# A change to a kernel

A Trainium2 kernel in raw Bass. Each change is traced through the code before it is run; then its result is given, and at the end why.

## The inputs

From the reference program:

~~~python
D_MODEL = 1024
BATCH = 1
SEQ = 512
DEPTH = 1
CHUNK = 64
EPS = 1e-6
ROPE_THETA = 10000.0
NEG_INF = -1e30
ATT_HEADS = 8
ATT_KV_HEADS = 2
ATT_HEAD_DIM = D_MODEL // ATT_HEADS
WINDOW = 128
WINDOW_CHUNKS = WINDOW // CHUNK
RET_HEADS = D_MODEL // 256
RET_QK_DIM = 256
RET_V_DIM = 512
PEER_HEADS = 8
N_KEYS = 128
N_EXPERTS = N_KEYS * N_KEYS
PEER_QUERY_DIM = 256
PEER_TOPK = 16
PEER_TOKEN_BLOCK = 128
PLE_DIM = 256
ATT_Q_W = ATT_HEADS * ATT_HEAD_DIM
ATT_KV_W = ATT_KV_HEADS * ATT_HEAD_DIM
RET_QK_W = RET_HEADS * RET_QK_DIM
RET_V_W = RET_HEADS * RET_V_DIM
IN_SPLITS = (ATT_Q_W, ATT_KV_W, ATT_KV_W, RET_QK_W, RET_QK_W, RET_V_W, RET_V_W, D_MODEL, D_MODEL)
IN_W = sum(IN_SPLITS)
kernel_name = "hybrid_swa_retention_peer_block"
_drawn_inputs = setup_inputs
def setup_inputs(seed: int = 0) -> dict:
    key = jax.random.key(seed)
    ks = jax.random.split(key, 20)
    f32 = jnp.float32
    nrm = lambda k, shape, scale: jax.random.normal(k, shape, f32) * scale
    gain = lambda k, shape: 1.0 + 0.02 * jax.random.normal(k, shape, f32)
    return {
        "x": nrm(ks[0], (BATCH, SEQ, D_MODEL), 1.0),
        "p": nrm(ks[1], (DEPTH, BATCH, SEQ, PLE_DIM), 1.0),
        "mix_norm": gain(ks[2], (DEPTH, D_MODEL)),
        "w_in": nrm(ks[3], (DEPTH, D_MODEL, IN_W), D_MODEL ** -0.5),
        "attn_sinks": nrm(ks[4], (DEPTH, ATT_HEADS), 1.0),
        "w_o_att": nrm(ks[5], (DEPTH, ATT_Q_W, D_MODEL), ATT_Q_W ** -0.5),
        "w_o_ret": nrm(ks[6], (DEPTH, RET_V_W, D_MODEL), RET_V_W ** -0.5),
        "w_out": nrm(ks[7], (DEPTH, D_MODEL, D_MODEL), D_MODEL ** -0.5),
        "ffn_norm": gain(ks[8], (DEPTH, D_MODEL)),
        "w_peer_query": nrm(ks[9], (DEPTH, D_MODEL, PEER_HEADS * PEER_QUERY_DIM), D_MODEL ** -0.5),
        "peer_sub_keys": nrm(ks[10], (DEPTH, 2, N_KEYS, PEER_QUERY_DIM // 2), (PEER_QUERY_DIM // 2) ** -0.5),
        "peer_down": nrm(ks[11], (DEPTH, N_EXPERTS, D_MODEL), D_MODEL ** -0.5),
        "peer_up": nrm(ks[12], (DEPTH, N_EXPERTS, D_MODEL), PEER_HEADS ** -0.5),
        "ple_norm": gain(ks[13], (DEPTH, D_MODEL)),
        "w_ple_gate": nrm(ks[14], (DEPTH, D_MODEL, D_MODEL), D_MODEL ** -0.5),
        "w_ple_proj": nrm(ks[15], (DEPTH, PLE_DIM, D_MODEL), PLE_DIM ** -0.5),
        "final_norm": gain(ks[16], (D_MODEL,)),
    }
def setup_inputs(seed=0):
    import zlib
    import numpy as np
    out = dict(_drawn_inputs(seed))
    spreads = {}
    factors = {'attn_sinks': 8.0, 'ple_norm': 38.508, 'final_norm': 8.173}
    for name, (base, spread) in spreads.items():
        noise = np.random.default_rng([zlib.crc32(name.encode()), seed]).standard_normal(out[name].shape)
        drawn = base * np.exp(spread * noise) if base else spread * noise
        out[name] = __import__('jax').numpy.asarray(drawn.astype(out[name].dtype))
    for name, factor in factors.items():
        out[name] = (out[name] * factor).astype(out[name].dtype)
    return out
~~~

## The kernel

This version passes the check below. Parts that the changes do not touch are left out, as marked.

~~~python
from contextlib import ExitStack
import numpy as np
import concourse.bass as bass
from concourse import mybir
F32 = mybir.dt.float32
F32R = mybir.dt.float32r
# ... lines 7 to 13 stand in the diff
PH, NKEY, TOPK = 8, 128, 16
PLE = 256
NEG = -1e30
P = 128
KT = D // P
TT = S // P
# ... lines 20 to 54 left out
UNIT = {k: n for n, k in enumerate(UNITS)}
DN0, UP0 = UNIT[("dn", 0)], UNIT[("up", 0)]
LEAD = 5
# ... lines 58 to 81 left out
for _k in OUT:
    if _k[0] in ("rv", "rg"):
        LAST_UNIT[_k] = UNIT[(_k[0], 4 * _k[1] + 3)]
    elif _k[0] == "wor":
        LAST_UNIT[_k] = UNIT[("wor", 4 * _k[1] + _k[2] // 2)]
    elif _k[0] == "av":
        LAST_UNIT[_k] = UNIT[("av", 1)]
    elif _k[0] == "pp":
# ... lines 90 to 93 left out
for _k, _n in OUT.items():
    if _k[0] in ("rv", "rg"):
        _units = range(LAST_UNIT[_k] - 3, LAST_UNIT[_k] + 1)
    elif _k[0] == "av":
# ... lines 98 to 102 left out
S_AT = [sum(S - P * i for i in range(j)) for j in range(TT)]
SMALL = 3 * P + 4 * KT + AH + 2 * NKEY + 32
SCRATCH = 15104
HALVES = (slice(0, S // 2), slice(S // 2, S))
TD = S - P
TDT = TD // P
NX = 16
TZ = TD - NX
TG = 32
NTG = TD // TG
# ... lines 113 to 144 stand in the diff
    return False, s if s < NMAIN else s - NX
def up_unit_of(n):
    return 15 * n // 16
FETCH_DOWN, FETCH_UP, ADD_UP_AT = {}, {}, {}
for _s, _u in enumerate(FETCH_AT):
    FETCH_DOWN.setdefault(DN0 + _u, []).append(_s)
for _n in range(NPAIR):
    FETCH_UP.setdefault(UP0 + LEAD + up_unit_of(_n), []).append(_n)
    ADD_UP_AT.setdefault(up_unit_of(_n) + AXPY_LAG, []).append(_n)
def block_program(nc, xT_d, w_d, small_d, rope_r_d, decay_d, rope_a_d, mask_d, pT_d, down_d, up_d, out_d):
    gate_d = nc.dram_tensor("gate_scratch", (NTG, P, NKEY * TG), F32, kind="Internal").ap()
    act_d = nc.dram_tensor("act_scratch", (NKEY // 2, P, 2 * TD), F32, kind="Internal").ap()
    x_d = nc.dram_tensor("x_scratch", (P, KT, S), F32, kind="Internal").ap()
    with ExitStack() as ctx:
        def sb(name, shape, dt=F32):
            return ctx.enter_context(nc.sbuf_tensor(name, shape, dt))
        def sem(name):
            return ctx.enter_context(nc.semaphore(name))
# ... lines 163 to 168 left out
        b_hi = sb("b_hi", [P, KT, S], F32R)
        b_lo = sb("b_lo", [P, KT, S], F32R)
        small = sb("small", [P, SMALL])
        ident, ones = small[:, 0:128], small[:, 128:256]
        iota = small[:, 256:384]
# ... lines 174 to 180 left out
        def cut(at, n):
            assert at + n <= SCRATCH, (at, n)
            return scr[:, at:at + n]
        def cut3(at, a, b):
            return cut(at, a * b).rearrange("p (a b) -> p a b", a=a)
        yacc = cut3(0, KT, S)
        tile2 = cut3(4096, 2, S)
        prod = cut(5120, S)
        sq = cut3(8704, 2, S)
        rrms = cut(10752, S)
        ssum = cut(11264, S)
# ... lines 192 to 196 left out
        r_v_hi, r_v_lo = b_hi[:, TT:, :], b_lo[:, TT:, :]
        r_prod = cut(9728, S)
        r_g = cut3(11776, TT, RDV)
        r_s_hi, r_s_lo = (b[:, 0:TT, :].rearrange("p a n -> p (a n)") for b in (b_hi, b_lo))
# ... lines 201 to 206 left out
        a_s = cut(8704, 2048).rearrange("p (b t k) -> p b t k", b=2, t=TT)
        a_pT = cut(10752, 1024).rearrange("p (t b q) -> p t b q", t=TT, b=2)
        rope_a = cut3(13824, 2, S)
        mask = cut(12800, 1024).rearrange("p (t k) -> p t k", t=TT)
        k_swap, q_swap = cut3(9728, 2, S), cut3(11776, 2, S)
# ... lines 212 to 224 stand in the diff
        expert_of = cut(14592, NPAIR).bitcast(U32)
        dots, gate_sparse, act_sparse = cut(14720, NPAIR), cut(14848, NPAIR), cut(14976, NPAIR)
        u_ring = xT.rearrange("p k t -> p (k t)").rearrange("p (r n) -> p r n", r=U_SLOTS)
        v_ring = cut3(6912, V_SLOTS, D)
        def v_slot(n):
            return v_ring[:, n % V_SLOTS, :]
        gsum = misc[:, 72:104]
# ... lines 232 to 246 stand in the diff
        gates = [x[:, 0:JQ * TD].rearrange("p (g j t) -> p g j t", g=NTG, j=JQ) for x in halves]
        acts = [x[:, JQ * TD:2 * JQ * TD].rearrange("p (j t) -> p j t", j=JQ) for x in halves]
        wgt = cut3(16 * TD, 2, TD)
        pT = cut3(10240, 2, S)
        y_tok = cut3(0, TT, D)
        pproj = [cut(at, S) for at in (*range(5632, 8704, S), *range(9728, 10752, S))]
        final = cut3(0, KT, S)
        bank = ctx.enter_context(nc.psum_tensor("bank", [P, 8, 512], F32))
# ... lines 255 to 287 left out
        max_ready, exp_ready, p_ready = sem("max_ready"), sem("exp_ready"), sem("p_ready")
        pt_done, pT_ready, pv_done = sem("pt_done"), sem("pT_ready"), sem("pv_done")
        qp_ready = sem("qp_ready")
# ... lines 291 to 297 stand in the diff
        ident_ready = sem("ident_ready")
        extra_ready, extra_dotted, extra_gelu = sem("extra_ready"), sem("extra_dotted"), sem("extra_gelu")
        filled, copies_ready = sem("filled"), sem("copies_ready")
        htok_done, expert_ready, dot_done = sem("htok_done"), sem("expert_ready"), sem("dot_done")
        u_landed = [sem(f"u_landed{i}") for i in range(U_SLOTS)]
        v_landed = [sem(f"v_landed{i}") for i in range(V_SLOTS)]
        keysT_ready, dots_gelu, act_sparse_ready = sem("keysT_ready"), sem("dots_gelu"), sem("act_sparse_ready")
# ... lines 305 to 308 left out
        gate_landed = [sem(f"gate_landed{i}") for i in range(3)]
# ... lines 310 to 315 left out
        dve_step = sem("dve_step")
        block = ctx.enter_context(nc.Block())
        w_rounds = w_d[0:NU // RAW * RAW].rearrange("(r s) p n -> s r p n", s=RAW)
        gate_quads = gate_d.rearrange("g p (i b n) -> b i p g n", b=2, n=JQ * TG)
        act_quads = act_d.rearrange("(i b a) p n -> b i p a n", b=2, a=2)
        gate_pairs = gate_d.rearrange("(i b) p n -> b i p n", b=2)
        act_pairs = act_d.rearrange("(i a) p n -> a i p n", a=STEP // 2)
# ... lines 323 to 331 stand in the diff
        YT_BANKS = (6, 7, 2, 3, 4, 5, 6, 7)
        def proj_bank(key):
            if key in ASIDE:
# ... lines 335 to 340 left out
        def wait_used(eng, u):
# ... lines 342 to 344 left out
            elif kind == "up":
# ... lines 346 to 370 left out
        def _(pool):
# ... lines 372 to 379 left out
            for u in range(first * RING, NU):
                pool.wait_ge(hi_done, u + 1)
                lower(u % RING).then_inc(lo_done, 1)
                for r in FETCH_DOWN.get(u, ()):
# ... lines 384 to 390 left out
                    elif n % TOPK == 0:
                        pool.wait_ge(expert_ready, n // TOPK + 1)
# ... lines 393 to 398 left out
                for n in FETCH_UP.get(u, ()):
                    if n == 0:
                        for b in range(2):
                            pool.wait_ge(gate_written[b], 16 * (NTG // 2))
# ... lines 403 to 409 left out
        def _(sc):
            ahead = [0]
            tiles = [0]
            def upper(u, u_mod):
# ... lines 414 to 417 left out
                nc.scalar.activation(w_hi[:, u_mod, :], raw[:, s, :], ACT.Copy).then_inc(hi_done, 1)
# ... lines 419 to 436 left out
            def swap_halves(r, dst):
                z = tile2[:, (tiles[0] - 1) % 2, :]
                for half in range(2):
                    at = slice(64 * half, 64 * half + 64)
                    other = slice(64 - 64 * half, 128 - 64 * half)
                    sc.dma_start(dst[at, r % 2, :], z[other]).then_inc(swapped[r % 2], 16)
# ... lines 443 to 455 left out
            def norm_upper(r, k):
                sc.wait_ge(normed_ready, KT * r + k + 1)
                nc.scalar.activation(h_hi[:, k, :], normed[:, k % 2, :], ACT.Copy).then_inc(h_hi_ready, 1)
# ... lines 459 to 475 left out
            def transposed_upper(i, cs):
                for c in cs:
                    sc.wait_ge(tr_done, 4 * i + c + 1)
                    nc.scalar.activation(b_hi[:, c, :], bank[:, 6 + c % 2, :], ACT.Copy).then_inc(b_hi_ready, 1)
            for i in range(RH):
# ... lines 481 to 488 left out
                for t in range(TT):
# ... lines 490 to 492 left out
                    nc.scalar.activation(r_v_hi[:, t, :], src, ACT.Copy).then_inc(rv_hi_ready, 1)
# ... lines 494 to 506 left out
            for t in range(TT):
                src = output(("av", t))
                nc.scalar.activation(a_v[:, t, :], src[:, 0:AKV * ADH], ACT.Copy).then_inc(av_ready, 1)
# ... lines 510 to 517 left out
            for i in range(AH + 4):
# ... lines 519 to 530 left out
                if 0 <= i - 3 < AH:
# ... lines 532 to 535 left out
                    nc.scalar.activation(a_pT.rearrange("p t b q -> p (t b q)"),
                                         bank[:, 5:7, :].rearrange("p a b -> p (a b)"), ACT.Copy).then_inc(pT_ready, 1)
                if 0 <= i - 4 < AH:
# ... lines 539 to 542 left out
                    nc.scalar.activation(b_hi[:, h, :], bank[:, 7, :], ACT.Copy).then_inc(b_hi_ready, 1)
            nc.scalar.activation(ident_r[:, :], ident, ACT.Copy).then_inc(ident_ready, 1)
            for m in range(1, KT):
                to_tile(("ga", m), ACT.Sigmoid)
            for m in range(KT):
                sc.wait_ge(yacc_ready, RH * KT + m + 1)
                nc.scalar.activation(h_hi[:, m, :], merged(m), ACT.Copy).then_inc(h_hi_ready, 1)
# ... lines 550 to 556 left out
            def key_scores(m):
# ... lines 558 to 560 left out
                nc.scalar.activation(s12[:, m % 8].rearrange("p t k -> p (t k)"), bank[:, 2 + m % 2, :],
                                     ACT.Copy).then_inc(s12_ready, 1)
# ... lines 563 to 573 left out
            for m in range(RAW_Q, 2 * PH):
                src = output(("pq", m))
                sc.wait_ge(ks_done, m - 1)
                nc.scalar.activation(tile2[:, m % 2, :], src, ACT.Copy).then_inc(qp_ready, 1)
# ... lines 578 to 580 left out
            key_scores(2 * PH - 1)
            run_ahead(DN0 + LEAD - 1)
            def gelu(i, c):
                e = STEP * i + c
                u = DN0 + LEAD + e
                if isinstance(i, int) and i == 0:
                    upper(u, u % RING)
                else:
                    sc.wait_ge(z_done, e - (RING - LEAD - 1))
                    upper(u, (DN0 + LEAD + c) % RING)
                sc.wait_ge(z_done, e + 1)
                if c % 2 == 0 and not (isinstance(i, int) and STEP * i + c < 4):
                    sc.wait_ge(act_written[c // 2 % 2], 32 * i + 16 * (c // 4))
                nc.scalar.activation(act[:, c % 4, 0:TZ], bank[:, c % 2, 0:TZ], ACT.Gelu_apprx_tanh).then_inc(act_ready, 1)
# ... lines 595 to 598 left out
            def stage_gates(j, q):
                b, t = q // (TG // 4), 4 * (q % (TG // 4))
                if t == 0 and not (isinstance(j, int) and j == 0):
                    sc.wait_ge(gate_written[b], 16 * j)
                sc.wait_ge(oh_used, 16 * j + (q + 1))
                nc.scalar.activation(stage[:, b, :, t:t + 4].rearrange("p j t -> p t j"), scattered(q),
                                     ACT.Copy).then_inc(stage_ready, 1)
            def store_gates(j, b):
                sc.wait_ge(stage_ready, 16 * j + 8 * (b + 1))
                sc.dma_start(gate_pairs[b][j], stage[:, b].rearrange("p j t -> p (j t)")).then_inc(gate_written[b], 16)
# ... lines 609 to 617 stand in the diff
            def gate_turn(j):
                for c in range(STEP):
                    stage_gates(j, 2 * c)
                    gelu(j + (FIRST_Z + 1), c)
                    stage_gates(j, 2 * c + 1)
                    if c == 1 and not (isinstance(j, int) and j == 0):
# ... lines 624 to 628 left out
            with sc.Fori(1, FIRST_Z) as i:
                gelu_turn(i)
            for c in range(STEP):
                if c < 2:
                    copies, h = ((copies_hi, h_hi), (copies_lo, h_lo))[c]
                    nc.scalar.activation(copies.rearrange("p k (g t) -> p k g t", t=NX),
                                         h[:, :, TZ:TD].unsqueeze(2).to_broadcast([P, KT, P // NX, NX]),
                                         ACT.Copy).then_inc(copies_ready, 1)
                if c == EXP_AT:
                    sc.wait_ge(top_ready, 1)
                    nc.scalar.activation(gate_s.rearrange("p t n -> p (t n)"), gate_s.rearrange("p t n -> p (t n)"),
                                         ACT.Exp).then_inc(gexp_ready, 1)
                if c == SELECT_AT:
# ... lines 642 to 647 stand in the diff
            for j in range(1, TOK_AT[0] + 1):
                gate_turn(j)
            sc.wait_ge(extra_dotted, 1)
            nc.scalar.activation(act_extra, dots_extra, ACT.Gelu_apprx_tanh).then_inc(extra_gelu, 1)
            with sc.Fori(TOK_AT[0] + 1, NTG // 2) as j:
                gate_turn(j)
            store_gates(NTG // 2 - 1, 1)
            sc.wait_ge(p_landed, 16)
            sc.wait_ge(oh_used, TD // 4)
            for k in range(2):
                nc.scalar.activation(b_hi[:, 6 + k, :], pT[:, k, :], ACT.Copy).then_inc(p_hi_ready, 1)
            def weight_upper(e, c):
                sc.wait_ge(wgt_ready, e + 1)
                if not isinstance(e, int) or e >= 4:
                    sc.wait_ge(up_done, e - 3)
                nc.scalar.activation(b_hi[:, c % 4, 0:TD], wgt[:, c % 2, :], ACT.Copy).then_inc(wgt_hi_ready, 1)
            def up_turn(i):
                last = i == NKEY // STEP - 1
                for c in range(STEP):
                    e = STEP * i + c
                    upper(UP0 + LEAD + e, (UP0 + LEAD + e) % RING)
                    if not last or c + AHEAD < STEP:
                        weight_upper(e + AHEAD, (c + AHEAD) % STEP)
                    if c % JQ == JQ - 1 and e // JQ + 3 < NKEY // JQ:
                        sc.wait_ge(wgt_ready, e + 1)
                        read_back(e // JQ + 3)
            for c in range(STEP):
                if c == STEP - 1:
# ... lines 676 to 684 stand in the diff
            nc.scalar.activation(dots, dots, ACT.Gelu_apprx_tanh).then_inc(dots_gelu, 1)
            read_back(2)
            for i in range(NKEY // STEP - 1):
                up_turn(i)
            sc.wait_ge(wgt_ready, NKEY - STEP)
            sc.dma_start(xT[:, :, :], x_d).then_inc(x_back, 16)
            up_turn(NKEY // STEP - 1)
            ahead[0] = UP0 + NKEY + LEAD
            def evict(t, b, at):
                nc.scalar.activation(y_tok[:, t, at], bank[:, b, :], ACT.Copy).then_inc(y_act_ready, 1)
            sc.wait_ge(wgt_ready, NKEY)
            sc.wait_ge(axpy_done, NPAIR)
            evict(TDT, 4, slice(0, 512))
            for t in range(TDT):
                if t < TDT - 1:
                    sc.wait_ge(up_tile_done, t + 1)
                else:
                    sc.wait_ge(up_done, NKEY)
                evict(t, UP_BANKS[t][0], slice(0, 512))
            def embed(m):
                src = output(("pp", m))
                nc.scalar.activation(pproj[m], src, ACT.Copy).then_inc(pproj_ready, 1)
# ... lines 707 to 735 left out
        def _(pe):
# ... lines 737 to 805 left out
            def retention_out(i):
                pe.wait_ge(b_ready, 4 * (i + 1))
                for m in range(KT):
                    columns(("wor", i, m), b_hi, b_lo, kt=4, u=UNIT[("wor", 4 * i + m // 2)],
                            at=P * (m % 2), width=2 * P)
# ... lines 811 to 920 left out
            for m in range(2 * PH):
# ... lines 922 to 926 left out
                if m == RAW_Q:
                    pe.wait_ge(ident_ready, 1)
                    token_rows(lambda h, k: h[:, k, TD:S])
# ... lines 930 to 933 left out
            key_scores(2 * PH - 1)
            def down(i, c, halfway=None):
                e = STEP * i + c
                pe.wait_ge(lo_done, e + (DN0 + 1))
                if isinstance(i, int) and i == 0 and c < 2:
# ... lines 939 to 942 left out
                for k in range(KT):
                    if k == KT // 2 and halfway is not None:
                        halfway()
                    ins = mm3(bank[:, c % 2, 0:TZ], w_hi[:, s, P * k:P * k + P], w_lo[:, s, P * k:P * k + P],
                              h_hi[:, k, 0:TZ], h_lo[:, k, 0:TZ], k == 0, k == KT - 1)
                ins.then_inc(z_done, 1)
            def down_turn(i):
                for c in range(STEP):
                    down(i, c)
            def scatter(j, q):
                pe.wait_ge(oh_ready, 16 * j + (q + 1))
# ... lines 954 to 962 stand in the diff
                for c in range(STEP):
                    down(j + (FIRST_Z + 1), c, halfway=lambda: scatter(j, 2 * c))
                    scatter(j, 2 * c + 1)
                    if isinstance(j, int) and (j, c) == REP_AT:
                        pe.wait_ge(dot_done, NMAIN)
                        pe.wait_ge(copies_ready, 2)
                        token_rows(lambda h, k: (copies_hi if h is h_hi else copies_lo)[:, k, :])
                    if isinstance(j, int) and (j, c) == TOK_AT:
                        pe.wait_ge(dot_done, NMAIN + NX)
                        token_rows(lambda h, k: h[:, k, TD:S])
            down_turn(0)
            with pe.Fori(1, FIRST_Z) as i:
                down_turn(i)
            for c in range(SELECT_AT):
                down(FIRST_Z, c)
            pe.wait_ge(s12_ready, 2 * PH)
            pe.wait_ge(sel_ready, 1)
            for t in range(TDT):
                for a in range(2):
                    nc.tensor.transpose(bank[:, 2 + a, P * t:P * t + P], sel_s[:, t, a, :], ident)
                ins = nc.tensor.transpose(bank[:, 6, P * t:P * t + P], gate_s[:, t, :], ident)
            ins.then_inc(selT_done, 1)
            for c in range(SELECT_AT, STEP):
                down(FIRST_Z, c)
            for j in range(TOK_AT[0] + 1):
                scatter_turn(j)
            with pe.Fori(TOK_AT[0] + 1, NTG // 2) as j:
                scatter_turn(j)
            down_turn(NKEY // STEP - 1)
            pe.wait_ge(stage_ready, TD // 4)
            def up(i, c):
# ... lines 994 to 997 left out
                last = isinstance(i, int) and i > 0 and c == STEP - 1
                s = (UP0 + c) % RING
                for t in range(TDT):
                    a = slice(P * t, P * t + P)
                    for n, b in enumerate(UP_BANKS[t]):
                        if first and b == 0:
                            pe.wait_ge(act_ready, NKEY)
# ... lines 1005 to 1035 left out
            last = UNIT[("pg", KT - 1)]
            pe.wait_ge(lo_done, last + 1)
# ... lines 1038 to 1046 left out
        def _(ve):
            steps = [0]
            tiles = [0]
            def step(ins):
                steps[0] += 1
                ins.then_inc(dve_step, 1)
                ve.wait_ge(dve_step, steps[0])
            counts = {}
            def mark(ins, signal):
                counts[signal.name] = counts.get(signal.name, 0) + 1
                ins.then_inc(signal, 1)
                ve.wait_ge(signal, counts[signal.name])
            tt, ts, stt = nc.vector.tensor_tensor, nc.vector.tensor_scalar, nc.vector.scalar_tensor_tensor
            done = [0]
            def dot():
# ... lines 1062 to 1064 left out
                if r in (0, NMAIN, NMAIN + NX):
                    ve.wait_ge(htok_done, 1 + (r >= NMAIN) + (r >= NMAIN + NX))
                ve.wait_ge(u_landed[r % U_SLOTS], 16 * (r // U_SLOTS + 1))
                row = u_ring[:, r % U_SLOTS, :]
# ... lines 1069 to 1074 left out
            def together(instructions, more=False):
                for ins in instructions:
                    steps[0] += 1
                    ins().then_inc(dve_step, 1)
                if more:
                    dot()
                ve.wait_ge(dve_step, steps[0])
            def gained_lower(r, k, lo, hi):
                ve.wait_ge(u_hi_ready, KT * r + k + 1)
                stt(out=lo[:, k, :], in0=xT[:, k, :], scalar=gains[:, r, k:k + 1], in1=hi[:, k, :].bitcast(F32),
                    op0=ALU.mult, op1=ALU.subtract).then_inc(u_ready, 1)
            def add_square(r, k):
                if k > 0:
# ... lines 1088 to 1091 left out
                    tt(ssum if k == KT - 1 else total, total, sq[:, k % 2, :], ALU.add).then_inc(sq_used, 1)
# ... lines 1093 to 1177 left out
            for i in range(RH):
# ... lines 1179 to 1192 left out
                for j in range(TT):
                    ve.wait_ge(rs_done, TT * i + j + 1)
                    n = S - P * j
                    at = slice(S_AT[j], S_AT[j] + n)
# ... lines 1197 to 1269 left out
            for m in range(KT):
                key = ("out", m)
                wait_output(ve, key)
                mark(tt(xT[:, m, :], proj_bank(key), xT[:, m, :], ALU.add), x_ready)
                ve.sem_inc(free_of(key), 1)
                if m > 0:
                    gained_lower(1, m - 1, b_lo, b_hi)
                    add_square(1, m - 1)
            gained_lower(1, KT - 1, b_lo, b_hi)
            add_square(1, KT - 1)
            def scaled_query(m):
# ... lines 1281 to 1284 left out
                mark(tt(tile2[:, m % 2, :], proj_bank(key), rrms, ALU.mult), qp_ready)
                ve.sem_inc(free_of(key), 1)
            norm_scale(1)
            nc.vector.memset(act[:, :, TZ:TD], 1.0).then_inc(filled, 1)
            scaled_query(0)
            step(nc.vector.tensor_copy(iota_p, iota))
            norm(1, {2: lambda: scaled_query(1), 6: lambda: scaled_query(2)})
            scaled_query(RAW_Q - 1)
            def best(lists, more=0):
                def each(f, dot_after):
                    together([lambda a=a: f(*a) for a in lists], dot_after)
                each(lambda src, rest, v, p: nc.vector.max(v[:, 0:8], src), more > 0)
                each(lambda src, rest, v, p: nc.vector.max_index(p[:, 0:8], v[:, 0:8], src), more > 1)
# ... lines 1298 to 1337 stand in the diff
                    dot()
            g4 = gate_s.rearrange("p t (h k) -> p (t h) k", h=PH)
            top3 = top.rearrange("p t h k -> p (t h) k")
            mark(tt(g4, top3, top3[:, :, 0:1].to_broadcast([P, TT * PH, TOPK]), ALU.subtract), top_ready)
            next_dots(DOTS_EXP)
            ve.wait_ge(gexp_ready, 1)
            step(nc.vector.tensor_reduce(gsum, g4, AX_X, ALU.add))
            step(nc.vector.reciprocal(gsum, gsum))
            mark(tt(g4, g4, gsum.unsqueeze(2).to_broadcast([P, TT * PH, TOPK]), ALU.mult), sel_ready)
# ... lines 1347 to 1379 stand in the diff
                        ve.wait_ge(dot_done, NMAIN + NX)
# ... lines 1381 to 1391 stand in the diff
                ve.wait_ge(p_hi_ready, k + 1)
                mark(tt(b_lo[:, 4 + k, :], pT[:, k, :], b_hi[:, 6 + k, :].bitcast(F32), ALU.subtract), p_split)
            next_dots(NLAST)
            def axpy(n):
                ve.wait_ge(v_landed[n % V_SLOTS], 16 * (n // V_SLOTS + 1))
                a = act_sparse[:, n:n + 1]
                if n == 0:
                    ins = ts(y_sparse, v_slot(n), a, None, ALU.mult)
                else:
                    ve.wait_ge(axpy_done, n)
                    ins = stt(out=y_sparse, in0=v_slot(n), scalar=a, in1=y_sparse, op0=ALU.mult, op1=ALU.add)
                ins.then_inc(axpy_done, 1)
            def weigh(e):
                c = e % STEP
                if e >= 2:
# ... lines 1407 to 1413 stand in the diff
                   gates[r][:, :, c % JQ, :], ALU.mult).then_inc(wgt_ready, 1)
                if e == AXPY_LAG - 1:
                    ve.wait_ge(dots_gelu, 1)
                    mark(tt(act_sparse, dots, gate_sparse, ALU.mult), act_sparse_ready)
# ... lines 1418 to 1420 left out
                tt(b_lo[:, c % 4, 0:TD], wgt[:, c % 2, :], b_hi[:, c % 4, 0:TD].bitcast(F32),
                   ALU.subtract).then_inc(wgt_split, 1)
            for e in range(NKEY):
                weigh(e)
            def evict(t, b, at):
                nc.vector.tensor_copy(y_tok[:, t, at], bank[:, b, :]).then_inc(y_dve_ready, 1)
            ve.wait_ge(axpy_done, NPAIR)
            evict(TDT, 5, slice(512, 1024))
            for t in range(TDT):
                if t < TDT - 1:
                    ve.wait_ge(up_tile_done, t + 1)
                else:
                    ve.wait_ge(up_done, NKEY)
                evict(t, UP_BANKS[t][1], slice(512, 1024))
            ve.wait_ge(x_back, 16)
            for m in range(KT + 2):
                if m < KT:
                    ve.wait_ge(yT_done, m + 1)
                    tt(xT[:, m, :], bank[:, YT_BANKS[m], :], xT[:, m, :], ALU.add).then_inc(up_added, 1)
# ... lines 1440 to 1467 left out
            for k in range(KT):
                stt(out=final[:, k, :], in0=xT[:, k, :], scalar=gains[:, 3, k:k + 1], in1=bank[:, 7, :],
                    op0=ALU.mult, op1=ALU.mult).then_inc(final_ready, 1)
# ... lines 1471 to 1537 left out
~~~

## The check

Each version is built for the chip and then run in the instruction-level simulator with its race detector on. The run must end, and the outputs must be finite and agree with the reference within bounds. A version can fail by a data race, a semaphore race, a deadlock, NaN or inf, wrong values, a read of memory that it has not written, or a refusal by the build. The simulator fills memory that was never written with NaN and refuses most reads of bytes that still belong to an earlier tile. The race detector takes semaphore waits and drains, with what follows from them, as order. Queue order serves between TensorE's matmuls and transposes, except in the row-tile case below; on another engine it does not order a compute instruction's write after an earlier compute instruction's read, whatever the distance. It also counts as data races, when nothing orders them, two engines on one PSUM bank and 32-partition quadrant, reads included; two matmuls from different row tiles of one tiling mode into one bank and quadrant; and two Pool instructions in which different Q7 cores both read or both write the same 16 partitions, the cores being counted from each operand's start partition. A wait on an engine's compute instruction covers its earlier compute instructions. Most reads of SBUF or PSUM bytes last written under another tensor's name are refused, padding included.

## Change 1, to the kernel above

~~~diff
--- before.py
+++ after.py
@@ -7,7 +7,7 @@
 U32 = mybir.dt.uint32
 ALU = mybir.AluOpType
 ACT = mybir.ActivationFunctionType
-AX_X = mybir.AxisListType.X
+AX_X, AX_XY = mybir.AxisListType.X, mybir.AxisListType.XY
 D, S, CHUNK, EPS = 1024, 512, 64, 1e-6
 AH, AKV, ADH = 8, 2, 128
 RH, RDK, RDV = 4, 256, 512
@@ -113,32 +113,38 @@
 JQ = 4
 STEP = 8
 FIRST_Z = 8
-EXP_AT, SELECT_AT = 3, 6
+EXP_AT, SELECT_AT = 4, 6
 AHEAD = 2
 RAW_Q = 4
 NPAIR = PH * TOPK
+WIDE_ROWS, NARROW = 4, 4
+NWIDE = WIDE_ROWS * TOPK
+NCAND = NWIDE + (TOPK - WIDE_ROWS) * NARROW
 U_SLOTS = 4
 V_SLOTS = 6
 PLAIN_HEADS = 4
-DOTS_DECODE, DOTS_HEAD = 2, 13
+DOTS_DECODE, DOTS_HEAD = 2, 15
 DOTS_EXP, DOTS_SELECT = 4, 4
 DOTS_EARLY = (PH - 1) * DOTS_DECODE + (PH - PLAIN_HEADS) * DOTS_HEAD + DOTS_EXP + DOTS_SELECT
-ODD = tuple(range(1, TG // 2, 2))
-DOT_QUADS = ((2, 2, 2, 2, 2, 2, 7, 9, 11, 13, 15), ODD, (1, 3, 5, 11, 13, 15)) + 3 * (tuple(sorted(ODD + (4, 10))),)
-NMAIN = DOTS_EARLY + DOT_QUADS[0].count(2)
+DOT_QUADS = ((1, 3, 5, 8, 9, 11, 12, 14, 15),
+             (0, 2, 3, 5, 6, 8, 9, 11, 12, 13),
+             (2, 4, 6, 8, 9, 11, 13, 15),
+             (1, 3, 4, 6, 8, 9, 11, 13, 15),
+             (1, 3, 4, 6, 8, 9, 11, 13, 15),
+             (1, 3, 4, 6, 8, 9, 11, 13, 15))
+NMAIN = DOTS_EARLY + 3
 NROWS = NPAIR + NX
-REP_AT, TOK_AT = (0, 1), (2, 4)
+REP_AT, TOK_AT, EXTRA_TURN = (0, 2), (1, 7), 5
 NGATE = sum(map(len, DOT_QUADS))
 NLAST = NROWS - DOTS_EARLY - NGATE
 AXPY_LAG = 8
-EARLY_FETCH = (8, 8, 9, 9, 11, 11, 14, 15, 15, 16, 16, 17, 18, 18, 21, 22, 22, 23, 24, 25, 26, 28, 29, 30, 31,
-               31, 32, 32, 33, 34, 34, 37, 37, 38, 38, 40, 42, 42, 44, 45, 47, 47, 48, 48, 49, 49, 51, 51, 53, 53,
-               54, 54, 55, 57, 57, 59, 59, 60, 60, 61, 62, 62, 63, 66, 66, 67, 68, 68, 70, 70, 72, 72, 73, 73)
-FETCH_AT = EARLY_FETCH + (74, 74, 75, 75, 76, 76)
-FETCH_AT += tuple(STEP * (FIRST_Z + 1 + j) + q // 2 + 3 for j in range(len(DOT_QUADS)) for q in DOT_QUADS[j])[6:]
-FETCH_AT += tuple(NKEY - STEP + 3 + 8 * i // NLAST for i in range(NLAST))
-assert len(EARLY_FETCH) == DOTS_EARLY and len(FETCH_AT) == NROWS
-assert all(x <= y for x, y in zip(FETCH_AT, FETCH_AT[1:])) and FETCH_AT[-1] < NKEY + LEAD
+FETCH_AT = (2, 2, 3, 3, 6, 7, 8, 9, 10, 10, 12, 12, 13, 14, 15, 16, 16, 18, 18, 19, 20, 22, 23, 24, 25,
+            26, 26, 27, 27, 28, 29, 29, 30, 31, 32, 33, 34, 35, 35, 36, 38, 39, 40, 41, 42, 42, 43, 43, 44, 45,
+            46, 46, 47, 48, 49, 50, 51, 52, 52, 54, 55, 56, 56, 57, 57, 58, 59, 60, 61, 62, 63, 63, 64, 65, 66,
+            67, 69, 70, 71, 71, 72, 72, 74, 75, 75, 76, 76, 77, 78, 80, 80, 81, 82, 83, 83, 84, 85, 85, 86, 87,
+            88, 88, 89, 90, 90, 93, 94, 95, 96, 96, 97, 98, 99, 100, 101, 102, 103, 104, 104, 105, 106, 107, 108, 109, 110,
+            111, 112, 112, 113, 114, 115, 116, 117, 118, 119, 120, 120, 121, 122, 123, 123, 124, 124, 125)
+assert len(FETCH_AT) == NROWS and all(x <= y for x, y in zip(FETCH_AT, FETCH_AT[1:])) and FETCH_AT[-1] < NKEY + LEAD
 def row_of(s):
     if NMAIN <= s < NMAIN + NX:
         return True, s - NMAIN
@@ -212,13 +218,13 @@
         smax, negmax, psum4, esink, rden = (misc[:, 48 + 4 * n:52 + 4 * n] for n in range(5))
         s12 = cut(5632, 4096).rearrange("p (m t k) -> p m t k", m=8, t=TT)
         taken = cut(1024, 1024).rearrange("p (t k) -> p t k", t=TT)
-        cand = cut(0, 1024).rearrange("p (t k) -> p t k", t=TT)
+        cand = cut(0, TT * NCAND).rearrange("p (t k) -> p t k", t=TT)
         val = cut(9728, 1024).rearrange("p (t m k) -> p t m k", t=TT, m=2 * PH)
         idx = cut(10752, 1024).bitcast(U32).rearrange("p (t m k) -> p t m k", t=TT, m=2 * PH)
         top = cut(2048, 512).rearrange("p (t h k) -> p t h k", t=TT, h=PH)
-        pos = cut(2560, 512).bitcast(U32).rearrange("p (t h k) -> p t h k", t=TT, h=PH)
-        posu = cut(3072, 128).bitcast(U32).rearrange("p (t a k) -> p t a k", t=TT, a=2)
-        posf = cut(3200, 128).rearrange("p (t a k) -> p t a k", t=TT, a=2)
+        pos = cut(2560, 512).bitcast(U32).rearrange("p (h t k) -> p h t k", t=TT, h=PH)
+        posu = cut(5120, 512).bitcast(U32)
+        posf = cut(3072, 512)
         pick = cut(0, 2048).rearrange("p (n j) -> p n j", j=TOPK)
         sel_s = cut(11776, 1024).rearrange("p (t a n) -> p t a n", t=TT, a=2)
         gate_s = cut(3584, 512).rearrange("p (t n) -> p t n", t=TT)
@@ -232,15 +238,16 @@
         two_halves, turned = cut3(8192, 2, NX), cut3(8224, 2, NX)
         copies_hi, copies_lo = (b.rearrange("p a n -> p (a n)").rearrange("p (k n) -> p k n", n=P)
                                 for b in (b_hi[:, 4:6, :], b_lo[:, 6:8, :]))
+        gates_s = cut(8320, TD)
         expert_extra = cut(8256, NX).bitcast(U32)
         ids_extra, dots_extra, act_extra = cut(8272, NX), cut(8288, NX), cut(8304, NX)
         stage = cut(0, 8192).rearrange("p (b j t) -> p b j t", b=2, t=TG)
         keysT = cut3(8704, 2, TD)
-        onehots = [b[:, 0:4, :].rearrange("p a n -> p (a n)").rearrange("p (b n q k) -> p b n q k", b=2, q=4, n=2)
-                   for b in (b_hi, b_lo)]
+        onehots = [b[:, 2 * n:2 * n + 2, :].rearrange("p a n -> p (a n)").rearrange("p (q x k) -> p q x k", q=2, k=P)
+                   for b in (b_hi, b_lo) for n in range(2)]
         gated = [cut3(at, 4, P) for at in (11264, 11776, 12288, 9600)]
-        def onehot(q, x, n):
-            return onehots[q // 2 % 2][:, q % 2, n, x, :]
+        def onehot(q, x):
+            return onehots[q // 2 % 2][:, q % 2, x, :]
         act = cut3(13056, 4, TD)
         spare = xT.rearrange("p k t -> p (k t)")[:, 0:8 * TD]
         halves = [cut(0, 8 * TD), cut(8 * TD, 8 * TD), spare]
@@ -291,7 +298,7 @@
         ks_done, s12_ready, s12_free = sem("ks_done"), sem("s12_ready"), sem("s12_free")
         top_ready, gexp_ready = sem("top_ready"), sem("gexp_ready")
         sel_ready, selT_done = sem("sel_ready"), sem("selT_done")
-        oh_compared, oh_ready, oh_used = sem("oh_compared"), sem("oh_ready"), sem("oh_used")
+        oh_ready, oh_used = sem("oh_ready"), sem("oh_used")
         stage_ready = sem("stage_ready")
         gate_written = [sem("gate_written0"), sem("gate_written1")]
         x_spilled, x_back = sem("x_spilled"), sem("x_back")
@@ -323,9 +330,10 @@
         def scattered(q):
             return bank[:, 2 + q % 2, :].rearrange("p (t j) -> p t j", t=4)
         keys_T = keysT.rearrange("p n (i b c) -> p n i b c", i=NTG // 2, b=2)
-        gates_T = bank[:, 6, 0:TD].rearrange("p (i b c) -> p i b c", i=NTG // 2, b=2)
+        gates_T = gates_s.rearrange("p (i b c) -> p i b c", i=NTG // 2, b=2)
         iota_p = bank[:, 6, TD:S]
-        idx_p = bank[:, 7, 0:P]
+        idx_p, ids_p = bank[:, 7, 0:P], bank[:, 7, P:P + TOPK]
+        row_col = bank[:, 7, 2 * P:S].rearrange("p (h t a k) -> p h t a k", h=2, t=TT, a=2)
         h_tok = bank[:, 4:6, :].rearrange("p b n -> p (b n)")
         y_sparse = bank[:, 4:6, :].rearrange("p b n -> p (b n)")
         UP_BANKS = ((6, 7), (2, 3), (0, 1))
@@ -609,9 +617,13 @@
             def gelu_turn(i):
                 for c in range(STEP):
                     gelu(i, c)
+            def gates_back(h, groups):
+                (i, b), r = divmod(h, 2), h % 3
+                sc.dma_start(gates[r][:, groups].rearrange("p g j t -> p g (j t)"), gate_quads[b][i][:, groups]
+                             ).then_inc(gate_landed[r], 16)
             def read_back(h):
                 (i, b), r = divmod(h, 2), h % 3
-                sc.dma_start(gates[r].rearrange("p g j t -> p g (j t)"), gate_quads[b][i]).then_inc(gate_landed[r], 16)
+                gates_back(h, slice(NTG - 1 if h < 2 else 0, NTG))
                 for par in range(2):
                     sc.wait_ge(act_written[par], 32 * i + 16 * (b + 1))
                 sc.dma_start(acts[r].rearrange("p (a j) t -> p a (j t)", a=2), act_quads[b][i]).then_inc(acts_landed[r], 16)
@@ -642,6 +654,7 @@
                     sc.wait_ge(selT_done, 1)
                     for n in range(2):
                         nc.scalar.activation(keysT[:, n, :], bank[:, 2 + n, 0:TD], ACT.Copy).then_inc(keysT_ready, 1)
+                    nc.scalar.activation(gates_s, bank[:, 6, 0:TD], ACT.Copy).then_inc(keysT_ready, 1)
                 gelu(FIRST_Z, c)
             gate_turn(0)
             sc.dma_start(pT[:, :, :], pT_d).then_inc(p_landed, 16)
@@ -676,9 +689,13 @@
                     for e in range(AHEAD):
                         weight_upper(e, e)
                 gelu(NKEY // STEP - 1, c)
-                if c == 2:
-                    for b in range(2):
-                        sc.wait_ge(gate_written[b], 16 * (NTG // 2))
+                if c == 0:
+                    sc.wait_ge(gate_written[0], 16 * (NTG // 2))
+                    sc.wait_ge(gate_written[1], 16 * (NTG // 2 - 1))
+                    for h in range(2):
+                        gates_back(h, slice(0, NTG - 1))
+                if c == 3:
+                    sc.wait_ge(gate_written[1], 16 * (NTG // 2))
                     read_back(0)
                     read_back(1)
             sc.wait_ge(dot_done, NROWS)
@@ -954,9 +971,9 @@
                 if not (isinstance(j, int) and 16 * j + q < 2):
                     pe.wait_ge(stage_ready, 16 * j + (q - 1))
                 else:
-                    pe.wait_ge(keysT_ready, 2)
+                    pe.wait_ge(keysT_ready, 3)
                 for x in range(4):
-                    ins = nc.tensor.matmul(scattered(q)[:, x, :], onehot(q, x, 0).bitcast(F32), gated[q % 4][:, x, :],
+                    ins = nc.tensor.matmul(scattered(q)[:, x, :], onehot(q, x).bitcast(F32), gated[q % 4][:, x, :],
                                            start=True, stop=True)
                 ins.then_inc(oh_used, 1)
             def scatter_turn(j):
@@ -1298,40 +1315,58 @@
                 each(lambda src, rest, v, p: nc.vector.match_replace(rest, v[:, 0:8], src, LOWEST), more > 2)
                 each(lambda src, rest, v, p: nc.vector.max(v[:, 8:16], rest), more > 3)
                 each(lambda src, rest, v, p: nc.vector.max_index(p[:, 8:16], v[:, 8:16], rest), more > 4)
+            def rows_and_columns(h, nh):
+                ps = pos[:, h:h + nh, :, :]
+                n = TT * nh * TOPK
+                u = [posu[:, n * c:n * c + n].rearrange("p (h t k) -> p h t k", t=TT, h=nh) for c in range(4)]
+                together([lambda: ts(u[0], ps, 4, None, ALU.logical_shift_right),
+                          lambda: ts(u[1], ps, 2, None, ALU.logical_shift_right),
+                          lambda: ts(u[2], ps, TOPK - 1, None, ALU.bitwise_and),
+                          lambda: ts(u[3], ps, NARROW - 1, None, ALU.bitwise_and)])
+                wide = posf[:, 0:n].rearrange("p (h t k) -> p h t k", t=TT, h=nh)
+                row, column = row_col[:, 0:nh, :, 0, :], row_col[:, 0:nh, :, 1, :]
+                step(stt(out=row, in0=u[1], scalar=float(WIDE_ROWS - NWIDE // NARROW), in1=u[0], op0=ALU.add, op1=ALU.max))
+                step(stt(out=wide, in0=row, scalar=float(WIDE_ROWS), in1=u[2], op0=ALU.is_lt, op1=ALU.mult))
+                step(tt(column, wide, u[3], ALU.max))
             def decode(h):
                 more = h > 0
                 at = slice(TOPK * h, TOPK * h + TOPK)
-                sel = sel_s[:, :, :, at]
-                together([lambda: ts(posu[:, :, 0, :], pos[:, :, h, :], 4, None, ALU.logical_shift_right),
-                          lambda: ts(posu[:, :, 1, :], pos[:, :, h, :], TOPK - 1, None, ALU.bitwise_and),
-                          lambda: nc.vector.tensor_copy(idx_p.rearrange("p (t a k) -> p t a k", t=TT, a=2),
-                                                        idx[:, :, 2 * h:2 * h + 2, :])])
-                step(nc.vector.tensor_copy(posf, posu))
-                together([lambda: tt(pick, posf.rearrange("p t a k -> p (t a k)").unsqueeze(2).to_broadcast([P, P, TOPK]),
-                                     iota_p[:, 0:TOPK].unsqueeze(1).to_broadcast([P, P, TOPK]), ALU.is_equal)], more)
+                sel = sel_s[:, 0:TDT, :, at]
+                idx4 = idx_p.rearrange("p (t a k) -> p t a k", t=TT, a=2)
+                step(nc.vector.tensor_copy(idx4, idx[:, :, 2 * h:2 * h + 2, :]))
+                step(ts(idx4[:, TDT, 0, :], idx[:, TDT, 2 * h, :], float(NKEY), None, ALU.mult))
+                rc = row_col[:, h % 2 if h < PH - 2 else 0].rearrange("p t a k -> p (t a k)")
+                together([lambda: tt(pick, rc.unsqueeze(2).to_broadcast([P, P, TOPK]),
+                                     iota[:, 0:TOPK].unsqueeze(1).to_broadcast([P, P, TOPK]), ALU.is_equal)], more)
                 p4 = pick.rearrange("p (n k) j -> p n k j", k=TOPK)
                 i4 = idx_p.rearrange("p (n j) -> p n j", j=TOPK).unsqueeze(2).to_broadcast([P, 2 * TT, TOPK, TOPK])
                 together([lambda: tt(p4, p4, i4, ALU.mult)], more)
-                step(nc.vector.tensor_reduce(sel.rearrange("p t a k -> p (t a) k"), p4, AX_X, ALU.add))
-                mark(stt(out=expert_of[:, at], in0=sel[:, TDT, 0, :], scalar=float(NKEY), in1=sel[:, TDT, 1, :],
-                         op0=ALU.mult, op1=ALU.add), expert_ready)
+                p3 = pick[:, 2 * TDT * TOPK:, :].rearrange("p (a k) j -> p k a j", a=2)
+                step(nc.vector.tensor_reduce(ids_p, p3, AX_XY, ALU.add))
+                mark(nc.vector.tensor_copy(expert_of[:, at], ids_p), expert_ready)
+                step(nc.vector.tensor_reduce(sel.rearrange("p t a k -> p (t a) k"), p4[:, 0:2 * TDT], AX_X, ALU.add))
             for m in range(2 * PH):
                 if m >= 2 * PLAIN_HEADS and m % 2 == 0:
-                    decode(m - 2 * PLAIN_HEADS)
-                    if m < 2 * PH - 2:
-                        decode(m - 2 * PLAIN_HEADS + 1)
+                    h, nh = m - 2 * PLAIN_HEADS, 2 if m < 2 * PH - 2 else 1
+                    rows_and_columns(h, nh)
+                    for d in range(nh):
+                        decode(h + d)
                 ve.wait_ge(s12_ready, m + 1)
                 best([(s12[:, m % 8, t, :], taken[:, t, 0:P], val[:, t, m, :], idx[:, t, m, :]) for t in range(TT)],
-                     4 if m >= 2 * PLAIN_HEADS else 0)
+                     5 if m >= 2 * PLAIN_HEADS else 0)
                 ve.sem_inc(s12_free, 1)
                 if m % 2 == 1:
                     h = m // 2
-                    together([lambda t=t: tt(cand[:, t, :].rearrange("p (a b) -> p a b", a=TOPK),
-                                             val[:, t, m - 1, :].unsqueeze(2).to_broadcast([P, TOPK, TOPK]),
-                                             val[:, t, m, :].unsqueeze(1).to_broadcast([P, TOPK, TOPK]), ALU.add)
-                              for t in range(TT)])
-                    best([(cand[:, t, :], taken[:, t, :], top[:, t, h, :], pos[:, t, h, :]) for t in range(TT)],
+                    together([lambda x=x: tt(x[0], val[:, :, m - 1, x[1]:x[2]].unsqueeze(3).to_broadcast([P, TT, x[2] - x[1], x[3]]),
+                                             val[:, :, m, 0:x[3]].unsqueeze(2).to_broadcast([P, TT, x[2] - x[1], x[3]]),
+                                             ALU.add)
+                              for x in ((cand[:, :, 0:NWIDE].rearrange("p t (a b) -> p t a b", a=WIDE_ROWS),
+                                         0, WIDE_ROWS, TOPK),
+                                        (cand[:, :, NWIDE:NCAND].rearrange("p t (a b) -> p t a b", b=NARROW),
+                                         WIDE_ROWS, TOPK, NARROW))])
+                    best([(cand[:, t, :], taken[:, t, 0:NCAND], top[:, t, h, :], pos[:, h, t, :]) for t in range(TT)],
                          5 if h >= PLAIN_HEADS else 0)
+            rows_and_columns(PH - 1, 1)
             decode(PH - 1)
             def next_dots(n):
                 for _ in range(n):
@@ -1347,33 +1382,26 @@
             step(nc.vector.tensor_copy(gate_sparse, gate_s[:, TDT, :]))
             next_dots(DOTS_SELECT)
             ve.wait_ge(selT_done, 1)
-            ve.wait_ge(keysT_ready, 2)
+            ve.wait_ge(keysT_ready, 3)
             step(stt(out=ids_extra, in0=keysT[:, 0, TZ:TD], scalar=float(NKEY), in1=keysT[:, 1, TZ:TD],
                      op0=ALU.mult, op1=ALU.add))
             turn(ids_extra)
             mark(tt(expert_extra, turned[:, 0, :], turned[:, 1, :], ALU.add), extra_ready)
             quads = TG // 4
-            def four_keys(j, q):
+            def one_hot(j, q):
+                if j > 0 or q >= 4:
+                    ve.wait_ge(oh_used, 16 * j + (q - 3))
                 c = 4 * (q % quads)
-                return keys_T[:, :, j, q // quads, c:c + 4].unsqueeze(3).to_broadcast([P, 2, 4, P])
-            def compare(j, q):
-                if not (isinstance(j, int) and 16 * j + q < 4):
-                    ve.wait_ge(oh_used, 16 * j + (q - 3))
-                tt(onehot(q, slice(0, 4), slice(0, 2)), iota_p.unsqueeze(1).unsqueeze(1).to_broadcast([P, 2, 4, P]),
-                   four_keys(j, q), ALU.is_equal).then_inc(oh_compared, 1)
-            def times_gate(j, q):
-                ve.wait_ge(oh_compared, 16 * j + (q + 1))
-                c = 4 * (q % quads)
-                gate = gates_T[:, j, q // quads, c:c + 4].unsqueeze(2).to_broadcast([P, 4, P])
-                tt(gated[q % 4], onehot(q, slice(0, 4), 1).bitcast(F32), gate, ALU.mult).then_inc(oh_ready, 1)
+                keys = keys_T[:, :, j, q // quads, c:c + 4]
+                tt(onehot(q, slice(0, 4)), iota_p.unsqueeze(1).to_broadcast([P, 4, P]),
+                   keys[:, 0, :].unsqueeze(2).to_broadcast([P, 4, P]), ALU.is_equal)
+                for x in range(4):
+                    ins = ts(gated[q % 4][:, x, :], iota_p, keys[:, 1, x:x + 1],
+                             gates_T[:, j, q // quads, c + x:c + x + 1], ALU.is_equal, ALU.mult)
+                ins.then_inc(oh_ready, 1)
             def one_hots(j):
-                last = j == NTG // 2 - 1
                 for q in range(2 * quads):
-                    if q + 1 < 2 * quads:
-                        compare(j, q + 1)
-                    elif not last:
-                        compare(j + 1, 0)
-                    times_gate(j, q)
+                    one_hot(j, q)
                     next_dots(DOT_QUADS[j].count(q))
                     if done[0] == NMAIN + NX and not extras[0]:
                         extras[0] = 1
@@ -1381,11 +1409,10 @@
                         turn(dots_extra)
                         mark(tt(dots_extra, turned[:, 0, :], turned[:, 1, :], ALU.add), extra_dotted)
             extras = [0]
-            compare(0, 0)
             for j in range(NTG // 2):
-                if j == NTG // 2 - 2:
+                if j == EXTRA_TURN:
                     ve.wait_ge(extra_gelu, 1)
-                    step(tt(bank[:, 6, TZ:TD], bank[:, 6, TZ:TD], act_extra, ALU.mult))
+                    step(tt(gates_s[:, TZ:TD], gates_s[:, TZ:TD], act_extra, ALU.mult))
                 one_hots(j)
             ve.wait_ge(oh_used, TD // 4)
             for k in range(2):
@@ -1407,7 +1434,7 @@
                     ve.wait_ge(wgt_split, e - 1)
                 h, r = e // JQ, e // JQ % 3
                 if c % JQ == 0:
-                    ve.wait_ge(gate_landed[r], 16 * (h // 3 + 1))
+                    ve.wait_ge(gate_landed[r], 16 * (h // 3 + (2 if r < 2 else 1)))
                     ve.wait_ge(acts_landed[r], 16 * (h // 3 + 1))
                 tt(wgt[:, c % 2, :].rearrange("p (g t) -> p g t", g=NTG),
                    acts[r][:, c % JQ, :].rearrange("p (g t) -> p g t", g=NTG),
~~~

### Trace

1. Hunks, in order.
 - Constants: `AX_XY`; `EXP_AT, SELECT_AT` = 4, 6; `NWIDE` = 64, `NCAND` = 112; `DOTS_HEAD` = 15; new `DOT_QUADS`, `FETCH_AT`, `REP_AT`, `TOK_AT`, `EXTRA_TURN`.
 - Buffers: `cand`, `pos`, `posu` at 5120, `posf` at 3072, `gates_s` at 8320, `onehots` as four sets.
 - Semaphores: `oh_compared` goes. PSUM: `ids_p` and `row_col` in bank 7; gates leave bank 6.
 - ScalarE: `gates_back` added, `read_back` split, a third `keysT_ready`, waits moved from c == 2 to c == 0 and c == 3.
 - PE: `keysT_ready` 3 and a one-index `onehot`.
 - VectorE: `rows_and_columns`, `decode`, smaller candidate lists, `one_hot`, the `EXTRA_TURN` multiply, and the `gate_landed` count.

2. Counts. `DOTS_EARLY` = 7·2 + 4·15 + 8 = 82 and NMAIN = 85. The quad lists have 9+10+8+27 = 54 entries, so NLAST = 144−82−54 = 8. `FETCH_AT` has 25·5+19 = 144 entries, as its assert requires. After turns 0 and 1, 82+19 = 101 = NMAIN + NX dots are done, the last at (1, 13). This precedes PE's `TOK_AT` wait after scatter (1, 15).

3. Can the early dots deadlock? `top_ready` follows 74 dots, and the 74th fetch is at unit 65. ScalarE reaches its `top_ready` wait after gelu e = 67, having issued upper for DN0+72. The 82nd fetch is at 72, while ScalarE stops at `selT_done` after upper DN0+74. The first extra fetch, at 76, needs `extra_ready`, for which PE needs only `lo_done` through e = 69. These close.

4. Dots in gate turns. After one_hot(j, q), ScalarE can reach upper of DN0 + 77 + 8j + q//2. Turn 0: q=8 needs 76 (bound 81), q=15 needs 80 (84). Turn 1: q=0 needs 81 (85), q=13 needs 88 (91). Turn 2: q=2 needs 88 (94). Turn 5 ends at 120 (124). The last eight end at 125, issued at e = 120. `REP_AT` (0, 2) waits for 85 dots, the last after q=5, whose slot needs `oh_used` 2. No cycle is visible.

5. Is the pruned candidate set right? With sorted lists, a top-16 pair has (i+1)(j+1) ≤ 16, so rows from 4 on need at most 3 columns; four are kept. Decode: for position 63, row = max(15−12, 3) = 3; for 64, max(4, 4) = 4; for 111, max(15, 6) = 15. The column is `pos & 15` when row < 4, else `pos & 3`. Values hold.

6. Operands of `decode`. `rc` is in PSUM and `iota` is now the SBUF copy, so only one tensor input is from PSUM, which the Trainium skill requires of VectorE. The `row` and `column` writes to PSUM are fp32. The id sum over (a, j) adds 128·i and j, since `idx4[:, TDT, 0, :]` was scaled. `sel_s[:, TDT]` is no longer written, and PE transposes only `range(TDT)`. `row_col` slots are h % 2 for h < 6 and 0 for heads 6 and 7, matching the writes.

7. Space. `gates_s` is 8320..8704, between `act_extra` and `keysT`; `s12` overlaps but is finished before `sel_ready`. `posu` is 5120..5632, between `tile2` and `s12`; the dot's operands are left out, so any further user there cannot be judged. `posf` ends where `gate_s` starts.

8. One-hots. Four quads cycle through four slots, and `one_hot` waits `oh_used` ≥ 16j+q−3, covering PE's read of quad q−4. The removed `oh_compared` ordered `times_gate` on `onehot`; the new `ts` reads `iota_p`, keys and `gates_s` instead, all ordered by `keysT_ready` 3. The multiply at turn 5 is a `step`, so later reads see it.

9. Moved read-back. At c == 0, ScalarE waits `gate_written[0]` ≥ 96 and `gate_written[1]` ≥ 16·5 = 80, then issues `gates_back(h, slice(0, 11))` for h = 0, 1. The DRAM side is covered: group 11 is the sixth b = 1 store, left for c == 3. Is the SBUF side free?
 - `stage` is `cut(0, 8192)` with b = 2: b = 0 is 0..4096, b = 1 is 4096..8192.
 - `gates[0]` groups 0..10 fill 0..1408, inside stage b = 0, covered by 96.
 - `gates[1]` starts at `halves[1]`, 8·384 = 3072. Each group is 4·32 = 128 elements, so 11 groups fill 3072..4480.
 - Elements 4096..4480 thus belong to stage b = 1.
 `store_gates(NTG // 2 - 1, 1)` reads `stage[:, 1]`, all of 4096..8192, and completes `gate_written[1]` at 96.

10. Does another wait order that sixth store before the write? After it ScalarE waits `p_landed`, `oh_used`, and inside gelu `landed[s]`, `z_done` and `act_written`. None is signalled by the store. `act_written[0]` ≥ 480 for gelu(15, 0) concerns stores of earlier turns. Both DMAs go out on ScalarE's queue, but the Trainium skill states that a queue does not order two DMAs; only the full completion semaphore does. The wait for 96 comes only at c == 3. Before the change both waits for 96 stood before every read-back. The overlap is unordered.

11. The remainder: `gate_landed` takes 16 twice for h = 0 and 1, and 32 is waited; h = 3 waits 48, h = 2 waits 16. Those counts match. `spare` still follows `dot_done` NROWS.

12. Weighing: arithmetic, slots and schedules hold on the printed lines. The fault is the DMA write to scratch 4096..4480 against the last gate store's read of the same bytes, with no wait between them on any schedule. The forecast is a data race, met at c == 0 of the last down turn.

Verdict before the run: it fails with a data race (chance of passing: 7 in 100).

### Result

The version passed the check. It also gave the right result on a Trainium2 chip.

## Why change 1 passed

A near version failed with a data race:

~~~text
RaceCondition: Single-core race (core 0)
WRITE(bank) without proper synchronization with prior op WRITE(bank) which is DVE instruction #724, but this WRITE is only synchronized with DVE instructions through #723.
Prior Instruction I-12924 : DVE TensorCopy wait:S[dve_step]>=504 out=[dt.float32@bank_set+3584:[[4096, 128], [1, 128]]] in=[dt.uint32@scr_set+10752:[[15104, 128], [256, 4], [1, 32]]]  update:S[dve_step]++1
[cut]
~~~

From that version to this one:

~~~diff
--- before.py
+++ after.py
@@ -1334,6 +1334,6 @@
                 sel = sel_s[:, 0:TDT, :, at]
                 idx4 = idx_p.rearrange("p (t a k) -> p t a k", t=TT, a=2)
-                together([lambda: nc.vector.tensor_copy(idx4, idx[:, :, 2 * h:2 * h + 2, :]),
-                          lambda: ts(idx4[:, TDT, 0, :], idx[:, TDT, 2 * h, :], float(NKEY), None, ALU.mult)])
+                step(nc.vector.tensor_copy(idx4, idx[:, :, 2 * h:2 * h + 2, :]))
+                step(ts(idx4[:, TDT, 0, :], idx[:, TDT, 2 * h, :], float(NKEY), None, ALU.mult))
                 rc = row_col[:, h % 2 if h < PH - 2 else 0].rearrange("p t a k -> p (t a k)")
                 together([lambda: tt(pick, rc.unsqueeze(2).to_broadcast([P, P, TOPK]),
~~~

The closest risk is in `decode`. `step(nc.vector.tensor_copy(idx4, ...))` fills all of `idx_p` in bank 7, then `ts(idx4[:, TDT, 0, :], ...)` overwrites 16 of those columns on the same engine. It holds because `step` ends with `ve.wait_ge(dve_step, steps[0])`, so the copy has completed before the scaling is issued.

The near version put both in one `together`, which issues every instruction before its single wait. Its message names the earlier write: a DVE `TensorCopy` to `bank_set+3584`, which is 7·512, the start of bank 7. The later write is synchronized only through #723, and the copy is #724. Its text is cut, but it is likely that `ts`. The deciding rule comes from the message and the check: two overlapping writes on VectorE need a wait or an explicit drain, not queue order.

The overlap that the trace blamed is real: `gates_back` for h = 1 writes 3072..4480, while the last gate store reads 4096..8192. No printed semaphore orders them, yet no race was reported. Both are ScalarE-queue DMAs over 128 partitions. The Trainium skill's page on DMA says that when a later descriptor of one engine's queue completes, an earlier one has finished reading. Likely that read-before-write order is what serves here; no run isolates it.

The trace in hindsight. The forecast was wrong. Step 10 went wrong: "a queue does not order two DMAs". The skill's warning concerns a DMA reading what an earlier one writes; for the earlier DMA's reads the same page gives a guarantee. Here the earlier DMA, `store_gates(NTG // 2 - 1, 1)`, reads SBUF and the later one writes it. Both are issued with `sc.dma_start` and cover all 128 partitions, which the page's swizzle gives to the same engines. Step 10 assumed the general rule without separating the two directions, and step 12 took the missing wait by itself for the fault. That page does not plainly promise the order for the start of a write, so doubt was fair and near certainty was not.

Step 6 visited `decode` and checked operand legality, the scaled value, `sel_s` and the `row_col` slots. It never asked what orders the copy and the `ts` on the same columns of bank 7; the two `step` calls would have closed that. Step 7 overlooked a printed user of the bytes it gave to `posu`: `prod = cut(5120, S)` covers the same 5120..5632. The counts in steps 2 to 5, 8 and 11 stand on a recount.

To carry over. When a change adds a second VectorE write inside a range just written, check for a completion wait or an explicit drain between the two. For two DMAs of one queue, separate an earlier read from an earlier write before calling a race.
